# A change to a kernel

A Trainium2 kernel in raw Bass. Each change is traced through the code before it is run; then its result is given, and at the end why.

## The inputs

From the reference program:

~~~python
D_MODEL = 1024
BATCH = 1
SEQ = 2048
DEPTH = 1
DEC_BATCH = 1
DEC_SEQ = 32
PAST_LEN = 1024
CHUNK = 64
MIX_WIDTH = D_MODEL
D_POOL = MIX_WIDTH // 2
POOL_WINDOWS = (2, 4, 8, 16)
POOL_GROUPS = len(POOL_WINDOWS)
POOL_GC = D_POOL // POOL_GROUPS
POOL_HIST = max(POOL_WINDOWS) - 1
D_ATTN = MIX_WIDTH - D_POOL
HEAD_DIM = 64
N_HEADS = D_ATTN // HEAD_DIM
N_KV_HEADS = 2
KV_GROUP = N_HEADS // N_KV_HEADS
N_IDX_HEADS = 8
D_IDX = 32
TOPK_MAX = 256
Q_BLOCK = 128
NUM_BUCKETS = 32
MAX_DISTANCE = 1024
EPS = 1e-6
ATTN_SCALE = HEAD_DIM ** -0.5
INDEX_SCALE = (D_IDX ** -0.5) * (N_IDX_HEADS ** -0.5)
_IN_SIZES = (D_POOL, D_POOL, N_HEADS * HEAD_DIM, N_KV_HEADS * HEAD_DIM, N_KV_HEADS * HEAD_DIM,
             N_IDX_HEADS * D_IDX, D_IDX, N_IDX_HEADS, D_ATTN)
IN_COLS = sum(_IN_SIZES)
_SPLITS = tuple(int(s) for s in np.cumsum(_IN_SIZES)[:-1])
kernel_name = "hybrid_pool_dsa_streaming_step"
_drawn_inputs = setup_inputs
def setup_inputs(seed: int = 0) -> dict:
    key = jax.random.key(seed)
    ks = jax.random.split(key, 16)
    f32 = jnp.float32
    return {
        "x_prompt": jax.random.normal(ks[0], (BATCH, SEQ, D_MODEL), f32),
        "x_sample": jax.random.normal(ks[1], (DEC_BATCH, DEC_SEQ, D_MODEL), f32),
        "cache_k": jax.random.normal(ks[2], (DEPTH, DEC_BATCH, PAST_LEN, N_KV_HEADS, HEAD_DIM), f32),
        "cache_v": jax.random.normal(ks[3], (DEPTH, DEC_BATCH, PAST_LEN, N_KV_HEADS, HEAD_DIM), f32),
        "cache_kidx": jax.random.normal(ks[4], (DEPTH, DEC_BATCH, PAST_LEN, D_IDX), f32),
        "state_pool": jax.random.normal(ks[5], (DEPTH, DEC_BATCH, POOL_HIST, D_POOL), f32),
        "rel_bias": 0.5 * jax.random.normal(ks[6], (NUM_BUCKETS, N_HEADS), f32),
        "g_pre": 1.0 + 0.01 * jax.random.normal(ks[7], (DEPTH, D_MODEL), f32),
        "w_in": jax.random.normal(ks[8], (DEPTH, D_MODEL, IN_COLS), f32) * D_MODEL ** -0.5,
        "w_pool": jax.random.normal(ks[9], (DEPTH, POOL_GROUPS, POOL_GC, POOL_GC), f32) * POOL_GC ** -0.5,
        "pool_scale": 1.0 + 0.01 * jax.random.normal(ks[10], (DEPTH, D_POOL), f32),
        "w_out": jax.random.normal(ks[11], (DEPTH, MIX_WIDTH, D_MODEL), f32) * MIX_WIDTH ** -0.5,
        "g_post": 1.0 + 0.01 * jax.random.normal(ks[12], (DEPTH, D_MODEL), f32),
    }
def setup_inputs(seed=0):
    import zlib
    import numpy as np
    out = dict(_drawn_inputs(seed))
    spreads = {}
    factors = {}
    for name, (base, spread) in spreads.items():
        noise = np.random.default_rng([zlib.crc32(name.encode()), seed]).standard_normal(out[name].shape)
        drawn = base * np.exp(spread * noise) if base else spread * noise
        out[name] = __import__('jax').numpy.asarray(drawn.astype(out[name].dtype))
    for name, factor in factors.items():
        out[name] = (out[name] * factor).astype(out[name].dtype)
    return out
~~~

## The kernel

This version passes the check below. Parts that the changes do not touch are left out, as marked.

~~~python
from contextlib import ExitStack
import numpy as np
import concourse.bass as bass
from concourse import mybir
ALU = mybir.AluOpType
ACT = mybir.ActivationFunctionType
AX = mybir.AxisListType
F32 = mybir.dt.float32
F32R = mybir.dt.float32r
BF16 = mybir.dt.bfloat16
F16 = mybir.dt.float16
I32 = mybir.dt.int32
U32 = mybir.dt.uint32
P = 128
D = 1024
DC = D // P
SEQ, DEC, PAST = 2048, 32, 1024
CHUNK = 64
NPT = SEQ // P
ST = NPT
NT = NPT + 1
TOKENS = NT * P
DPOOL, NG = 512, 4
HIST = 15
UOFF = 16
NH, HD, NKV, GRP = 8, 64, 2, 4
NIH, DI = 8, 32
TOPK = 256
NBUCKETS = 32
EPS = 1e-6
ATTN_SCALE = HD ** -0.5
INDEX_SCALE = (DI ** -0.5) * (NIH ** -0.5)
C_U, C_GA, C_Q, C_K, C_V, C_QI, C_KI, C_WI, C_GB = 0, 512, 1024, 1536, 1664, 1792, 2048, 2080, 2088
COLS = 2600
BASE = {"GB": C_GB, "Q": C_Q, "GA": C_GA, "U": C_U}
FIRST_ORDER = [(kind, g) for g in range(4) for kind in ("GB", "Q", "GA", "U")]
LAST_ORDER = [(kind, g) for g in range(4) for kind in ("U", "GA")] + [(kind, g) for g in range(4) for kind in ("GB", "Q")]
GROUP = DC * P
TMW = C_GB - C_K
BIAS_TILES = 6
BIAS_W = BIAS_TILES * P
GLEN = BIAS_W + P - 1
MASKED = -1e30
UNSEEN = -2.0
LEAST = -3e38
ZOOM_AT = 16
ALL_ROUNDS = 26
EXPONENT = 0x7F800000
INVERSE = float(254 << 23)
MAGIC = float(0x5F3759DF)
EARLY = range(TOPK // P, 6)
SEARCH_PIECES = [(r, r + 2) for r in range(0, ALL_ROUNDS, 2)]
BLOCKS = [(0, 4), (4, 4), (8, 4), (12, 2), (14, 3)]
SHARES = {4: [4, 4, 4, 4], 2: [8, 8], 3: [3, 3, 10]}
def key_tiles(t):
    return t + 1 if t < NPT else PAST // P + 1
def place_of(t):
    return t if t < NPT else PAST // P
def score_chunks(t):
    n = key_tiles(t) * P
    return [(a, min(a + 1024, n)) for a in range(0, n, 1024)]
# ... lines 62 to 64 left out
    def scale(n):
        while unscaled and n:
            steps.append(("WG", *unscaled.pop(0)))
            n -= 1
# ... lines 69 to 71 left out
    def spread(k):
        for _ in range(min(k, len(pending))):
            steps.append(pending.pop(0))
    def project(step, left):
        k = -(-len(pending) // left) if left > 0 else 0
        pieces = [pending.pop(0) for _ in range(min(k, len(pending), 2 * DC if step[0] == "TM" else DC))]
        aside = [short.pop(0) for _ in range(min(len(short), 2))]
        for i, piece in enumerate(aside):
            pieces.insert((i + 1) * (len(pieces) + len(aside) - i) // (len(aside) + 1) if pieces else i, piece)
        inside[step] = pieces
        steps.extend(pieces)
        steps.append(step)
    def seek():
        if seeking:
            steps.append(seeking.pop(0))
            if steps[-1][0] == "SM" and seeking:
                steps.append(seeking.pop(0))
    windows, short = [], []
    def pool_part():
        while windows:
            steps.append(("PD", *windows[0]))
            short.append(("PL", *windows.pop(0)))
    def transposes(t):
        short.extend(("TR", t, part) for part in range(3))
    def settle():
        while short:
            steps.append(short.pop(0))
    def scores(t):
        return [("I", t, h, c) for c in range(len(score_chunks(t))) for h in range(NIH)] if t >= TOPK // P else []
# ... lines 101 to 103 left out
        todo = [(k, b, g) for k, g in (LAST_ORDER if last else FIRST_ORDER)]
# ... lines 105 to 167 left out
def number(steps):
    fa, fg, fd, fi = {}, {}, {}, {}
    for s in steps:
        k = s[0]
        if k == "H":
            fa["H", s[1], 0] = len(fa)
            fa["H", s[1], 1] = len(fa)
        elif k == "TM":
            fa["TM", s[1], 0] = len(fa)
            fa["TM", s[1], 1] = len(fa)
        elif k in ("Q", "U"):
            fa[s] = len(fa)
        elif k in ("GB", "GA"):
            fg[s] = len(fg)
        elif k in ("TR", "PL", "CK", "HIST", "NP"):
            fd[s] = len(fd)
        elif k == "I":
            fi[s] = len(fi)
    return fa, fg, fd, fi
def build(nc, A):
    ctx = ExitStack()
    with ctx:
        keep = {}
        def sb(stack, name, shape, dt):
            return stack.enter_context(nc.sbuf_tensor(name, shape, dt))
        def sem(name):
            return ctx.enter_context(nc.semaphore(name))
        def dram(name, shape, dt=F32):
            return nc.dram_tensor(name, shape, dt, kind="Internal").ap()
        q_dram = [dram(f"q_{part}_scratch", (P, NT, GRP, P)) for part in ("high", "low")]
        gb_dram = dram("gb_scratch", (P, GRP, TOKENS))
        ma_dram = dram("ma_scratch", (P, NG, TOKENS))
        s_dram = dram("s_scratch", (NT, P, SEQ))
        m_dram = dram("mask_scratch", (EARLY[-1] + 1, P, SEQ), BF16)
        g_dram = dram("bias_scratch", (NH, P, GLEN))
        k_dram = dram("sample_keys_scratch", (NKV, P, PAST + P))
        identf = sb(ctx, "identf", [P, P], F32)
        identb = sb(ctx, "identb", [P, P], BF16)
        onesb = sb(ctx, "onesb", [P, P], BF16)
        k2 = [sb(ctx, f"k2_{kv}", [P, SEQ], F32R) for kv in range(NKV)]
        home = sb(ctx, "home", [P, 16 * GROUP + DC * TMW], F32)
        loaded = {name: ctx.enter_context(nc.semaphore(name)) for name in ("eb_in", "v_in", "S_in0")}
        xs_at = nc.sbuf_base
        xs = sb(ctx, "xs", [P, 3, D], F32)
        first_q = [nc.alloc_sbuf_tensor_at(f"first_q{i}", [P, NKV, GRP, P], F32R, offset=xs_at + 4 * D * i)
                   for i in range(3)]
        loaded |= {name: ctx.enter_context(nc.semaphore(name)) for name in ("qh_in0", "qh_in1", "ql_in0")}
        unit = sb(ctx, "unit", [P, NT], F32)
        banks = [ctx.enter_context(nc.psum_tensor(f"bank{i}", [P, 512], F32)) for i in range(4)]
        wide = [ctx.enter_context(nc.psum_tensor(f"wide{i}", [P, 1024], F32)) for i in range(2)]
        phase1(nc, A, sb, sem, identf, identb, onesb, k2, home, loaded, unit, xs, first_q, banks, wide, q_dram, gb_dram,
               ma_dram, s_dram, m_dram, g_dram, k_dram)
        phase2(nc, A, sb, sem, identf, identb, onesb, k2, home, loaded, unit, xs, first_q, banks, wide, q_dram, gb_dram,
               ma_dram, s_dram, m_dram, g_dram, k_dram)
def inverse_root(dve, done, n, ms, y, tmp, ss, scale):
    dve.tensor_scalar(ms, ss, scale, EPS, ALU.mult, ALU.add).then_inc(done, 1)
    n += 1
    dve.wait_ge(done, n)
    dve.tensor_scalar(y.bitcast(I32), ms.bitcast(I32), -0.5, MAGIC, ALU.mult, ALU.add).then_inc(done, 1)
    n += 1
    for _ in range(3):
        dve.wait_ge(done, n)
        dve.tensor_tensor(tmp, y, ms, ALU.mult).then_inc(done, 1)
        n += 1
        dve.wait_ge(done, n)
        dve.scalar_tensor_tensor(tmp, tmp, -0.5, y, ALU.mult, ALU.mult).then_inc(done, 1)
        n += 1
        dve.wait_ge(done, n)
        dve.scalar_tensor_tensor(y, tmp, 1.5, y, ALU.add, ALU.mult).then_inc(done, 1)
        n += 1
    dve.wait_ge(done, n)
    return n
class Search:
    def __init__(self, sb, st, tiles, keys):
        self.above = sb(st, f"above{keys}", [P, keys], BF16)
        self.reach = sb(st, f"reach{keys}", [P, keys], BF16)
        self.cand, self.cnt, self.side, self.room, self.lo, self.hi = (
            sb(st, f"search{keys}_{i}", [P, tiles], F32) for i in range(6))
def half_width(r):
    return 2.0 ** -r
def normalise(dve, done, n, B, scores, units):
    for s, unit in zip(scores, units):
        dve.tensor_scalar(s, s, unit, None, ALU.mult).then_inc(done, 1)
    dve.memset(B.cand[:, 0:len(scores)], 0.0).then_inc(done, 1)
    return n + len(scores) + 1
def recentre(dve, done, n, B, scores):
    m = len(scores)
    dve.wait_ge(done, n)
    for i, s in enumerate(scores):
        dve.tensor_scalar(s, s, B.cand[:, i:i + 1], None, ALU.subtract).then_inc(done, 1)
    dve.wait_ge(done, n + m)
    dve.memset(B.cand[:, 0:m], 0.0).then_inc(done, 1)
    return n + m + 1
# ... lines 261 to 278 left out
def choose(dve, done, n, B, i, s):
    def link(ins):
        nonlocal n
        ins.then_inc(done, 1)
        n += 1
    half = half_width(ALL_ROUNDS - 1)
    col = slice(i, i + 1)
    w = s.shape[1]
    dve.wait_ge(done, n)
    link(dve.tensor_scalar(B.lo[:, col], B.cand[:, col], half, None, ALU.subtract))
    link(dve.tensor_scalar(B.hi[:, col], B.cand[:, col], half, None, ALU.add))
    dve.wait_ge(done, n)
    link(dve.tensor_scalar(B.above[:, 0:w], s, B.hi[:, col], None, ALU.is_gt, ALU.add, accum_out=B.cnt[:, col]))
    link(dve.tensor_scalar(B.reach[:, 0:w], s, B.lo[:, col], None, ALU.is_ge))
    dve.wait_ge(done, n)
    link(dve.tensor_scalar(B.room[:, col], B.cnt[:, col], -1.0, float(TOPK), ALU.mult, ALU.add))
    link(dve.tensor_tensor_scan(s, B.reach[:, 0:w], B.above[:, 0:w], 0.0, ALU.add, ALU.subtract))
    link(dve.tensor_tensor(B.above[:, 0:w], B.reach[:, 0:w], B.above[:, 0:w], ALU.add))
    dve.wait_ge(done, n)
    link(dve.scalar_tensor_tensor(B.reach[:, 0:w], s, B.room[:, col], B.above[:, 0:w],
                                  ALU.is_gt, ALU.is_ge))
    dve.wait_ge(done, n)
    return n
def homes(home):
    EB = home[:, 0:6 * GROUP].rearrange("p (h n) -> p h n", h=NH)
    S0 = home[:, 6 * GROUP:8 * GROUP]
    wout = home[:, 8 * GROUP:16 * GROUP].rearrange("p (c n) -> p c n", c=DC)
    vx = home[:, 16 * GROUP:16 * GROUP + NPT * 3 * HD].rearrange("p (j a d) -> p j a d", j=NPT, a=3)
    ma = home[:, 16 * GROUP + NPT * 3 * HD:16 * GROUP + NPT * 3 * HD + 2 * NG * P]\
        .rearrange("p (i g n) -> p i g n", i=2, g=NG)
    return EB, S0, wout, vx, ma
def load_q_tile(sp, out, part, t, came):
    both = part[:, t].rearrange("(k d) j n -> d k (j n)", k=NKV)
    for half in range(2):
        sp.dma_start(out[half * HD:(half + 1) * HD].rearrange("p k j n -> p k (j n)"), both).then_inc(came, 16)
def phase1(nc, A, sb, sem, identf, identb, onesb, k2, home, loaded, unit, xs, first_q, banks, wide, q_dram, gb_dram, ma_dram,
           s_dram, m_dram, g_dram, k_dram):
    steps, inside = phase1_steps()
    in_projection = {piece for pieces in inside.values() for piece in pieces}
    fa, fg, fd, fi = number(steps)
    norm_order = {s[1]: i for i, s in enumerate(x for x in steps if x[0] == "N")}
    pool_order = {s[1:]: i for i, s in enumerate(x for x in steps if x[0] == "PL")}
    with ExitStack() as st:
        WT = home[:, 16 * GROUP:16 * GROUP + DC * TMW].rearrange("p (c n) -> p c n", c=DC)
        WG = {part: home[:, i * GROUP:(i + 1) * GROUP].rearrange("p (c n) -> p c n", c=DC)
# ... lines 324 to 344 left out
        S = sb(st, "S", [P, 2, 1024], F32)
# ... lines 346 to 349 left out
        U = sb(st, "U", [P, NG, UOFF + 512], F32)
        win = sb(st, "win", [P, 2, UOFF + 512], F32)
        B = Search(sb, st, 1, key_tiles(EARLY[-1]) * P)
# ... lines 353 to 356 left out
        G = sb(st, "G", [NH, GLEN], F32)
# ... lines 358 to 405 left out
        def width(b):
            return BLOCKS[b][1] * P if b < len(BLOCKS) - 1 else 2 * P + DEC
        def span(b):
            return width(b) if b < len(BLOCKS) - 1 else 2 * P + UOFF + DEC
        def place_in_block(t):
            return P * (t - max(t0 for t0, _ in BLOCKS if t0 <= t))
        def index_keys(t):
            return kiT if t < NPT else kiTs
        chunk_order = {(t, c): i for i, (t, c) in enumerate(
            (t, c) for t in range(TOPK // P, NT) for c in range(len(score_chunks(t))))}
        def chunks_to(t):
            return sum(len(score_chunks(u)) for u in range(TOPK // P, t + 1))
        def stores_of(i, n):
            return 16 * len(range(i, n, 2))
        with nc.Block() as block:
            @block.sync
            def _(sp):
                def load_x(i, t):
                    if i >= 3:
                        prev = [u for u in norm_order if norm_order[u] == i - 3][0]
                        sp.wait_ge(fa_full, fa["H", prev, 1] + 1)
                    if t == ST:
                        sp.wait_ge(x_zeroed, 1)
                        sp.dma_start(xs[0:DEC, i % 3, :], A["x_sample"][0]).then_inc(x_in[i % 3], 16)
                    else:
                        sp.dma_start(xs[:, i % 3, :], A["x_prompt"][0, t * P:(t + 1) * P, :]).then_inc(x_in[i % 3], 16)
# ... lines 432 to 461 left out
                def load_ck(j):
                    if j >= 2:
                        sp.wait_ge(ck_split, j - 1)
                    sp.dma_start(ck[:, j % 2, :], A["cache_k"][0, 0, j * P:(j + 1) * P].rearrange("t k d -> t (k d)"))\
                      .then_inc(ck_in[j % 2], 16)
                load_ck(0)
                load_ck(1)
                def store_keys(j):
                    sp.wait_ge(kst_full, j + 1)
                    sp.dma_start(k_dram[:, :, j * P:(j + 1) * P].rearrange("k p n -> p k n"), kst[:, j % 2])\
                      .then_inc(ks_out[j % 2], 16)
# ... lines 473 to 587 left out
            def _(pool):
# ... lines 589 to 598 left out
                for s in steps:
# ... lines 600 to 604 left out
                    elif s[0] == "PD":
                        b, g = s[1:]
                        w = 2 << g
                        T = span(b)
# ... lines 609 to 652 left out
            def _(act):
                def bias_row():
                    act.wait_ge(g_full, 1)
                    act.wait_ge(nfar_done, 1)
                    act.activation(G[:, 0:512], banks[2][0:NH, :], ACT.Exp, bias=nfar[:]).then_inc(g_exp, 1)
                    act.activation(G[:, 512:GLEN], banks[3][0:NH, 0:GLEN - 512], ACT.Exp, bias=nfar[:])\
                       .then_inc(g_exp, 1)
                def store_parts(j):
                    if j >= 2:
                        act.wait_ge(ks_out[j % 2], 16 * (j // 2))
                    return act.activation(kst[:, j % 2].rearrange("p k n -> p (k n)"), banks[3][:, 0:NKV * P], ACT.Copy)\
                              .then_inc(kst_full, 1)
                def turn(k):
                    if k - 1 in low_parts:
                        act.wait_ge(fa_free, k)
                low_parts = {fa[x] for x in steps if x[0] == "Q"}
                for s in steps:
# ... lines 670 to 716 left out
                    elif s[0] == "U":
# ... lines 718 to 723 left out
                        if b == len(BLOCKS) - 1:
                            act.activation(U[:, g, 2 * UOFF + 2 * P:2 * UOFF + 2 * P + DEC], banks[k % 2][:, 2 * P:T], ACT.Copy)
                            T = 2 * P
                        act.activation(U[:, g, UOFF:UOFF + T], banks[k % 2][:, 0:T], ACT.Copy).then_inc(fa_free, 1)
                    elif s[0] in ("GB", "GA"):
                        k = fg[s]
                        T = width(s[1])
# ... lines 731 to 785 left out
            def _(pe):
                def fa_bank(key):
                    k = fa[key]
                    if k >= 2:
                        pe.wait_ge(fa_free, k - 1)
                    return banks[k % 2]
                def fd_bank(key):
                    k = fd[key]
                    if k >= 1:
                        pe.wait_ge(fd_free, k)
                    else:
                        pe.wait_ge(g_exp, 2)
                    return banks[3]
                def contract(out, stationary, moving, pieces=(), by_row_block=None):
                    for c in range(DC):
                        if by_row_block is not None:
                            pe.wait_ge(by_row_block, c + 1)
                        mm = pe.matmul(out, stationary(c), moving(c), start=(c == 0), stop=(c == DC - 1))
                        if c < DC - 1:
                            for piece in pieces[c * len(pieces) // (DC - 1):(c + 1) * len(pieces) // (DC - 1)]:
                                if piece[0] == "I":
                                    score(*piece)
                                else:
                                    aside(*piece)
                    return mm
                def score(_, t, h, c):
                    k = fi["I", t, h, c]
                    a, b = score_chunks(t)[c]
                    if k >= 2:
                        pe.wait_ge(fi_free, k - 1)
                    pe.wait_ge(fd_free, fd["TR", t, 2] + 1)
                    for x in range(a, b, 512):
                        y = min(x + 512, b)
                        mm = pe.matmul(wide[k % 2][:, x - a:y - a], qiT[:, t % 2, h, :], index_keys(t)[:, x:y],
                                       start=True, stop=True)
                    mm.then_inc(fi_full, 1)
                def aside(*s):
# ... lines 823 to 845 left out
                    elif s[0] == "PL":
                        b, g = s[1:]
                        T = width(b)
# ... lines 849 to 852 left out
                        if b == len(BLOCKS) - 1:
                            pe.matmul(bank[:, 2 * P:T], wpool[:, g, :], fin[:, 2 * P + UOFF:2 * P + UOFF + DEC], start=True,
                                      stop=True)
                            T = 2 * P
# ... lines 857 to 862 left out
                for s in steps:
# ... lines 864 to 883 left out
                    elif s[0] in ("Q", "GA", "U", "GB"):
                        b, g = s[1:]
                        T = width(b)
# ... lines 887 to 918 left out
            def _(dve):
                n = 0
                splits = 0
                def split_high(parts, src):
                    dve.tensor_copy(parts[:, :, 0, :].bitcast(F32R), src).then_inc(dve_chain, 1)
                def split_low(parts, src):
                    return dve.tensor_tensor(parts[:, :, 1, :], src, parts[:, :, 0, :], ALU.subtract)
                for s in steps:
# ... lines 927 to 1000 left out
                    elif s[0] in ("GB", "GA"):
                        k = fg[s]
                        T = width(s[1])
# ... lines 1004 to 1032 left out
                    elif s[0] == "I":
# ... lines 1034 to 1042 left out
                        if h == 0:
                            dve.tensor_scalar(row, relu[:, k % 2, 0:b - a], w, None, ALU.mult).then_inc(relu_used, 1)
                            continue
                        dve.wait_ge(relu_used, k)
# ... lines 1047 to 1058 left out
                        if c:
                            dve.tensor_tensor(peak[:, 0:1], peak[:, 0:1], peak[:, 1:2], ALU.max).then_inc(dve_chain, 1)
                            n += 1
                            dve.wait_ge(dve_chain, n)
                        dve.tensor_scalar(unit[:, t:t + 1], peak[:, 0:1], 1e-20, None, ALU.max).then_inc(dve_chain, 1)
                        dve.tensor_scalar(small[:, 3:4], peak[:, 0:1], 1e-20, UNSEEN, ALU.max, ALU.mult)\
                           .then_inc(dve_chain, 1)
                        n += 2
                        dve.wait_ge(dve_chain, n)
                        bits = unit[:, t:t + 1].bitcast(I32)
                        dve.tensor_scalar(bits, bits, EXPONENT, None, ALU.bitwise_and).then_inc(dve_chain, 1)
                        n += 1
                        dve.wait_ge(dve_chain, n)
                        dve.tensor_scalar(bits, bits, -1.0, INVERSE, ALU.mult, ALU.add).then_inc(dve_chain, 1)
                        n += 1
                        blind, x = (slice(0, CHUNK), b - CHUNK) if t < NPT else (slice(0, P), PAST + DEC)
                        unseen = S[blind, i % 2, x - a:b - a]
                        dve.tensor_scalar(unseen, unseen, 0.0, small[blind, 3:4], ALU.mult, ALU.add).then_inc(s_ready, 1)
def phase2(nc, A, sb, sem, identf, identb, onesb, k2, home, loaded, unit, xs, first_q, banks, wide, q_dram, gb_dram, ma_dram,
           s_dram, m_dram, g_dram, k_dram):
    def chunks(t):
        n = key_tiles(t) * P
        return [(a, min(a + 512, n)) for a in range(0, n, 512)]
    def near(t, kt):
        return place_of(t) - kt < BIAS_TILES
    fx, fl, near_count = {}, {}, {}
# ... lines 1085 to 1089 left out
        for kv in range(NKV):
# ... lines 1091 to 1094 left out
    def jobs(t):
        return [(t, kv, kt) for kv in range(NKV) for kt in range(key_tiles(t))] if 0 <= t < NT else []
    def last_fl(t, kv=NKV - 1):
        return fl[t, kv, key_tiles(t) - 1]
    def last_fx(t):
        return fx[t, NH - 1, len(chunks(t)) - 1]
    max_banks = [banks[0][:], banks[1][:], wide[1][:, 512:1024]]
    def maxima_of(t):
        return [(t, h, c) for h in range(NH) for c in range(len(chunks(t)))] if 0 <= t < NT else []
    NSK = PAST // P + 1
    FIRST = EARLY[-1] + 1
    HALVED = 1 + 3 * ZOOM_AT
    def searched(t):
        return FIRST <= t < NT
    def sslot(t):
        return (t - FIRST) % 3
    def in_order(*series):
        placed = []
        for s, (items, first, last) in enumerate(series):
            for i, x in enumerate(items):
                placed.append((first + (last - first) * i / max(len(items), 1), s, i, x))
        return [x for *_, x in sorted(placed, key=lambda e: e[:3])]
    def pe_step(t):
        before = t - 2 if 0 <= t - 2 < NT else None
        outs = [("O", before, i, c) for i in range(2) for c in range(DC)]
        outs = outs if before is not None else []
        return in_order(([("A", *j) for j in jobs(t)], 0.0, 1.0),
                        ([("M", *m) for m in maxima_of(t + 1)], 0.08, 0.78),
                        (outs[:8], 0.04, 0.46), (outs[8:], 0.54, 0.98))
    def dve_step(t):
        u = t + 2
        rounds = [("R", u, r) for r in range(ZOOM_AT, ALL_ROUNDS)] if searched(u) else []
        return in_order((rounds, 0.0, 0.8), ([("M", *m) for m in maxima_of(t + 1)], 0.08, 0.78),
                        ([("I", t - 1)] if 0 <= t - 1 < NT else [], 0.2, 0.2),
                        ([("P", t - 3)] if 0 <= t - 3 < NT else [], 0.5, 0.5),
                        ([("S", t + 1)] if 0 <= t + 1 < NT else [], 0.79, 0.79),
                        ([("C", u)] if searched(u) else [], 0.9, 0.9))
    def act_step(t):
        u = t + 3
        pieces = []
        if searched(u):
            pieces = [("N", u)]
            for r in range(ZOOM_AT):
                pieces += [("K", u, r), ("T", u, r)]
        return in_order(([("E", *j) for j in jobs(t)], 0.0, 1.0), (pieces, 0.02, 0.96),
                        ([("Y", t - 2, 0)] if 0 <= t - 2 < NT else [], 0.5, 0.5),
                        ([("Y", t - 2, 1)] if 0 <= t - 2 < NT else [], 1.0, 1.0))
    with ExitStack() as st:
# ... lines 1143 to 1147 left out
        S = [S0, S1[:, 0, :], S1[:, 1, :]]
        B = Search(sb, st, 1, SEQ)
        mask = sb(st, "mask", [P, 3, SEQ], BF16)
# ... lines 1151 to 1159 left out
        E = sb(st, "E", [P, 4, GRP, P], F32)
        shift = sb(st, "shift", [P, 2, NH, P], BF16)
        osum = sb(st, "osum", [P, 2, 512], F32)
        den = sb(st, "den", [P, 2, 512], F32)
        yT = sb(st, "yT", [P, 2, 4, P], F32)
        sq = sb(st, "sq", [P, 512], BF16)
        mxp = sb(st, "mxp", [P, NH, 4], F32)
        nmax = sb(st, "nmax", [P, NH], F32)
        ss2 = sb(st, "ss2", [P, NT, 2], F32)
        root = sb(st, "root", [P, 4], F32)
        osb = sb(st, "osb", [P, 2, D], F32)
        eb_in, v_in = loaded["eb_in"], loaded["v_in"]
        wout_in = sem("wout_in")
# ... lines 1173 to 1177 left out
        S_used = sem("S_used")
# ... lines 1179 to 1187 left out
        mask_done = sem("mask_done")
        plain_mask = sem("plain_mask")
        fx_full, fx_free = sem("fx_full"), sem("fx_free")
        shift_done = sem("shift_done")
        fl_full, fl_free = sem("fl_full"), sem("fl_free")
        biased = sem("biased")
        pv_step = sem("pv_step")
        sums_out, recip_done = sem("sums_out"), sem("recip_done")
        mean_done, yT_done = sem("mean_done"), sem("yT_done")
        o_full, o_free = sem("o_full"), sem("o_free")
        post_done = sem("post_done")
        res_done = sem("res_done")
        with nc.Block() as block:
            @block.sync
            def _(sp):
                def load_S(t):
                    if not searched(t):
                        return
                    if t >= FIRST + 3:
                        sp.wait_ge(S_used, t - FIRST - 2)
                    n = key_tiles(t) * P
                    sp.dma_start(S[sslot(t)][:, 0:n], s_dram[t, :, 0:n]).then_inc(S_in[sslot(t)], 16)
                def load_mask(t):
                    if t in EARLY:
                        if t >= 3:
                            sp.wait_ge(fl_full, last_fl(t - 3) + 1)
                        n = key_tiles(t) * P
                        sp.dma_start(mask[:, t % 3, 0:n], m_dram[t, :, 0:n]).then_inc(mask_in[t % 3], 16)
                def load_high(t):
                    if t < NT:
                        if t >= 3:
                            sp.wait_ge(fl_full, last_fl(t - 3) + 1)
                        load_q_tile(sp, qh[t % 3][:].bitcast(F32), q_dram[0], t, qh_in[t % 3])
                def load_low(t):
                    if t < NT:
                        if t >= 2:
                            sp.wait_ge(fl_full, last_fl(t - 2) + 1)
                        load_q_tile(sp, ql[t % 2][:].bitcast(F32), q_dram[1], t, ql_in[t % 2])
                load_mask(2)
                load_high(2)
                def load_out_weights(i):
                    sp.dma_start(home[:, (8 + 4 * i) * GROUP:(12 + 4 * i) * GROUP],
                                 A["w_out"][:, 4 * i * GROUP:4 * (i + 1) * GROUP]).then_inc(wout_in, 16)
                for t in range(NT + 3):
                    if t >= 1:
                        load_low(t + 1)
                        load_high(t + 2)
# ... lines 1235 to 1242 left out
                    if 0 <= b < NT:
                        if b >= 2:
                            sp.wait_ge(o_full, 2 * (b - 1))
                        sp.dma_start(ma[:, b % 2], ma_dram[:, :, b * P:(b + 1) * P]).then_inc(ma_in[b % 2], 16)
                    if t == 1:
                        load_S(FIRST + 1)
                        load_S(FIRST + 2)
                        load_out_weights(1)
                        sp.dma_start(gpost[:], A["g_post"].broadcast_to([P, D])).then_inc(gpost_in, 16)
                    if t + 4 >= FIRST + 3:
                        load_S(t + 4)
                    if t >= 3:
                        b = t - 3
                        sp.wait_ge(res_done, b + 1)
                        if b < NPT:
                            sp.dma_start(A["y_prompt"][0, b * P:(b + 1) * P, :], osb[:, b % 2, :])\
                              .then_inc(y_out[b % 2], 16)
                        else:
# ... lines 1261 to 1266 left out
                    if t == 4:
                        sp.wait_ge(vx_set, 2)
                        for kv in range(NKV):
                            sp.dma_start(k2s[kv][:].bitcast(F32), k_dram[kv]).then_inc(ks_in, 16)
                            sp.dma_start(vxs[:, 0:PAST // P, 2 * kv, :],
                                         A["cache_v"][0, 0, :, kv].rearrange("(j p) d -> p j d", p=P))\
                              .then_inc(ks_in, 16)
                            sp.dma_start(vxs[0:DEC, PAST // P, 2 * kv, :], A["new_v_sample"][0, 0, :, kv])\
                              .then_inc(ks_in, 16)
                    load_mask(t + 3)
                for i in range(2):
                    sp.wait_ge(y_out[i], 16 * len(range(i, NT, 2)))
            @block.gpsimd
            def _(pool):
                def mean(t):
                    pool.wait_ge(recip_done, t + 1)
                    pool.tensor_tensor(osum[:, t % 2], osum[:, t % 2], den[:, t % 2], ALU.mult)\
                        .then_inc(mean_done, 1)
                    pool.wait_ge(gb_in[t % 2], 16 * (t // 2 + 1))
                    if t >= 2:
                        pool.wait_ge(o_full, 2 * (t - 1))
                    pool.wait_ge(mean_done, t + 1)
                    pool.tensor_tensor(yT[:, t % 2].rearrange("p j n -> p (j n)"), osum[:, t % 2], gb[:, t % 2],
                                       ALU.mult).then_inc(yT_done, 1)
                def residual(t):
                    r = P if t < NPT else DEC
                    pool.wait_ge(xr_in, 16 * (t + 1))
                    pool.wait_ge(post_done, t + 1)
                    pool.tensor_tensor(osb[0:r, t % 2, :], osb[0:r, t % 2, :], xr[0:r, :], ALU.add)\
                        .then_inc(res_done, 1)
                for t in range(TOPK // P):
                    n = key_tiles(t) * P
                    pool.memset(mask[:, t, 0:n], 0.0).then_inc(plain_mask, 1)
                    pool.wait_ge(plain_mask, 2 * t + 1)
                    pool.memset(mask[0:CHUNK, t, n - CHUNK:n], MASKED).then_inc(plain_mask, 1)
                pool.memset(vx[:, :, 1, :], 2.0).then_inc(vx_set, 1)
                for t in range(FIRST, NT):
                    pool.memset(enough[:, t:t + 1], key_tiles(t) * P - 2.0 * TOPK + 1.5).then_inc(enough_set, 1)
                pool.memset(vxs[:], 2.0).then_inc(vx_set, 1)
                pool.wait_ge(eb_in, 16)
                for t in range(NT + 3):
                    todo = jobs(t)
                    for i in range(len(todo) + 1):
                        if i == len(todo) // 3 and 0 <= t - 1 < NT:
                            mean(t - 1)
                        if i == 2 * len(todo) // 3:
                            if t - 3 >= 0:
                                residual(t - 3)
                        if i < len(todo) and near(t, todo[i][2]):
                            _, kv, kt = todo[i]
                            k = fl[t, kv, kt]
                            off = (place_of(t) - kt) * P
                            pool.wait_ge(fl_free, k + 1)
                            pool.tensor_tensor(E[:, k % 4], E[:, k % 4],
                                               EB[:, kv * GRP:(kv + 1) * GRP, off:off + P], ALU.mult)\
                                .then_inc(biased, 1)
            @block.scalar
            def _(act):
                def take_sums(t, kv):
                    act.wait_ge(pv_step, last_fl(t, kv) + 1)
                    if t >= 2:
                        act.wait_ge(yT_done, t - 1)
                    own = slice(kv * HD, (kv + 1) * HD)
                    other = slice((1 - kv) * HD, (2 - kv) * HD)
                    act.activation(osum[own, t % 2], wide[0][own, kv * 512:(kv + 1) * 512], ACT.Copy)\
                       .then_inc(sums_out, 1)
                    act.activation(den[own, t % 2], wide[0][other, kv * 512:(kv + 1) * 512], ACT.Copy)\
                       .then_inc(sums_out, 1)
                load_q_tile(act, ql[1][:].bitcast(F32), q_dram[1], 1, ql_in[1])
                def halved_by(t, r, part):
                    return HALVED * (t - FIRST) + 1 + 3 * r + part
                act.wait_ge(enough_set, NT - FIRST)
                waiting = []
                for t in range(NT + 2):
                    for kind, *at in act_step(t):
                        if kind == "N":
                            u = at[0]
                            s = S[sslot(u)][:, 0:key_tiles(u) * P]
                            act.wait_ge(S_in[sslot(u)], 16 * ((u - FIRST) // 3 + 1))
                            act.activation(s, s, ACT.Copy, scale=unit[:, u:u + 1]).then_inc(halved, 1)
                        elif kind == "K":
# ... lines 1348 to 1357 left out
                        elif kind == "T":
                            u, r = at
                            if r == 0 and u >= FIRST + 2:
                                act.wait_ge(cand_taken, u - FIRST - 1)
                            act.wait_ge(halved, halved_by(u, r, 1))
                            act.activation(act_side[:], act_sum[:], ACT.Sign, bias=enough[:, u:u + 1])\
# ... lines 1364 to 1381 left out
                        else:
                            _, kv, kt = at
                            k = fl[t, kv, kt]
                            act.wait_ge(fl_full, k + 1)
                            if k >= 4:
                                act.wait_ge(pv_step, k - 3)
                            act.activation(E[:, k % 4], banks[2 + k % 2][:].rearrange("p (j n) -> p j n", j=GRP),
                                           ACT.Exp).then_inc(fl_free, 1)
                            while waiting and last_fl(*waiting[0]) <= k - 2:
                                take_sums(*waiting.pop(0))
                            if kt == key_tiles(t) - 1:
# ... lines 1393 to 1397 left out
            def _(pe):
# ... lines 1399 to 1411 left out
                def logits(t, kv, kt):
                    k = fl[t, kv, kt]
                    if kv == 0 and kt == 0:
                        pe.wait_ge(ql_in[t % 2], 32 * (t // 2 + 1))
                        pe.wait_ge(shift_done, t + 1)
                    if k >= 2:
                        pe.wait_ge(fl_free, k - 1)
# ... lines 1419 to 1425 left out
                    pe.matmul(bank, onesb[:], shift[:, t % 2, kv * GRP:(kv + 1) * GRP], start=False, stop=True)\
                      .then_inc(fl_full, 1)
                def weighted_values(t, kv, kt):
                    k = fl[t, kv, kt]
# ... lines 1430 to 1433 left out
                    if kt == 0 and t >= 1:
                        pe.wait_ge(sums_out, 4 * (t - 1) + 2 * (kv + 1))
                    if k == 0:
                        pe.wait_ge(v_in, 32)
                        pe.wait_ge(vx_set, 1)
                    values = vx if t < NPT else vxs
                    pe.matmul(wide[0][:, kv * 512:(kv + 1) * 512],
                              values[:, kt, kv:kv + 2, :].rearrange("p a d -> p (a d)"),
                              E[:, k % 4].rearrange("p j n -> p (j n)"), start=(kt == 0),
                              stop=(kt == key_tiles(t) - 1)).then_inc(pv_step, 1)
                def output(t, i, c):
                    if i == 0 and c == 0:
# ... lines 1446 to 1473 left out
            def _(dve):
                n = 0
                def link(ins):
                    nonlocal n
                    ins.then_inc(dk, 1)
                    n += 1
                def continue_search(u):
                    nonlocal n
                    dve.wait_ge(halved, HALVED * (u - FIRST + 1))
                    dve.tensor_scalar(B.cand[:], minus_cand[:, u % 2:u % 2 + 1], -1.0, None, ALU.mult)\
                       .then_inc(cand_taken, 1)
                    dve.wait_ge(cand_taken, u - FIRST + 1)
                def set_mask(u):
                    nonlocal n
                    w = key_tiles(u) * P
                    if u > FIRST:
                        dve.wait_ge(mask_done, u - FIRST)
                    n = choose(dve, dk, n, B, 0, S[sslot(u)][:, 0:w])
                    dve.wait_ge(fl_full, last_fl(u - 3) + 1)
                    dve.tensor_scalar(mask[:, u % 3, 0:w], B.reach[:, 0:w], MASKED, None, ALU.mult)\
                       .then_inc(mask_done, 1)
                    dve.memset(B.room[:], 0.0).then_inc(S_used, 1)
                def maximum(t, h, c):
                    if h == 0 and c == 0:
                        if t < TOPK // P:
                            dve.wait_ge(plain_mask, 2 * (t + 1))
                        elif t in EARLY:
                            dve.wait_ge(mask_in[t % 3], 16 * ((t - EARLY[0]) // 3 + 1))
                        else:
                            dve.wait_ge(mask_done, t - FIRST + 1)
                    k = fx[t, h, c]
                    a, b = chunks(t)[c]
                    dve.wait_ge(fx_full, k + 1)
                    if k >= 2:
                        dve.wait_ge(fx_free, k - 1)
                    dve.tensor_tensor_reduce(junk[:, k % 2, 0:b - a], max_banks[k % 3][:, 0:b - a], mask[:, t % 3, a:b],
                                             1.0, LEAST, ALU.add, ALU.max, mxp[:, h, c:c + 1]).then_inc(fx_free, 1)
                def set_shift(t):
                    dve.wait_ge(fx_free, last_fx(t) + 1)
                    link(dve.tensor_reduce(nmax[:], mxp[:, :, 0:len(chunks(t))], AX.X, ALU.max, negate=True))
                    dve.wait_ge(dk, n)
                    if t >= 2:
                        dve.wait_ge(fl_full, last_fl(t - 2) + 1)
                    for h in range(NH):
                        ins = dve.tensor_scalar(shift[:, t % 2, h, :], identb[:], nmax[:, h:h + 1], None, ALU.mult)
                    ins.then_inc(shift_done, 1)
                def invert_sums(t):
                    dve.wait_ge(sums_out, 4 * (t + 1))
                    dve.reciprocal(den[:, t % 2], den[:, t % 2]).then_inc(recip_done, 1)
                def post_norm(t):
                    nonlocal n
                    dve.wait_ge(o_free, 4 * (t + 1))
                    link(dve.tensor_tensor(root[:, 3:4], ss2[:, t, 0:1], ss2[:, t, 1:2], ALU.add))
                    dve.wait_ge(dk, n)
                    n = inverse_root(dve, dk, n, root[:, 0:1], root[:, 1:2], root[:, 2:3], root[:, 3:4], 1.0 / D)
                    dve.wait_ge(gpost_in, 16)
                    dve.scalar_tensor_tensor(osb[:, t % 2], osb[:, t % 2], root[:, 1:2], gpost[:], ALU.mult, ALU.mult)\
                       .then_inc(post_done, 1)
# ... lines 1532 to 1548 left out
INPUTS = ["x_prompt", "x_sample", "cache_k", "cache_v", "cache_kidx", "state_pool", "rel_bias", "g_pre", "w_in",
          "w_pool", "pool_scale", "w_out", "g_post"]
OUTPUTS = {
# ... lines 1552 to 1577 left out
    def ordered(columns):
        return columns.reshape(1, D, NKV, GRP, HD).transpose(0, 1, 3, 2, 4).reshape(1, D, NH * HD)
    def by_partition(rows):
        return rows.reshape(DC, P, -1).transpose(1, 0, 2).reshape(P, -1)
# ... lines 1582 to 1589 left out
def program(nc, arrays):
    A = {n: nc.dram_tensor(n, a.shape, mybir.dt.from_np(a.dtype), kind="ExternalInput").ap() for n, a in arrays.items()}
    for n, shape in OUTPUTS.items():
        A[n] = nc.dram_tensor(n, shape, F32, kind="ExternalOutput").ap()
    build(nc, A)
def kernel(**inputs):
    import concourse.bacc as bacc
    from concourse.bass_utils import run_bass_kernel_spmd
    nc = bacc.Bacc("TRN2", target_bir_lowering=False, num_devices=1, dynamic_dma_scratch_size=1024)
    arrays = layout(inputs)
    program(nc, arrays)
    r = run_bass_kernel_spmd(nc, [arrays], core_ids=[0])
    return tuple(r.results[0][n] for n in OUTPUTS)
~~~

## The check

Each version is built for the chip and then run in the instruction-level simulator with its race detector on. The run must end, and the outputs must be finite and agree with the reference within bounds. A version can fail by a data race, a semaphore race, a deadlock, NaN or inf, wrong values, a read of memory that it has not written, or a refusal by the build. The simulator fills memory that was never written with NaN and refuses most reads of bytes that still belong to an earlier tile. The race detector takes semaphore waits and drains, with what follows from them, as order. Queue order serves between TensorE's matmuls and transposes, except in the row-tile case below; on another engine it does not order a compute instruction's write after an earlier compute instruction's read, whatever the distance. It also counts as data races, when nothing orders them, two engines on one PSUM bank and 32-partition quadrant, reads included; two matmuls from different row tiles of one tiling mode into one bank and quadrant; and two Pool instructions in which different Q7 cores both read or both write the same 16 partitions, the cores being counted from each operand's start partition. A wait on an engine's compute instruction covers its earlier compute instructions. Most reads of SBUF or PSUM bytes last written under another tensor's name are refused, padding included.

## Change 1, to the kernel above

~~~diff
--- before.py
+++ after.py
@@ -201,6 +201,7 @@
         m_dram = dram("mask_scratch", (EARLY[-1] + 1, P, SEQ), BF16)
         g_dram = dram("bias_scratch", (NH, P, GLEN))
         k_dram = dram("sample_keys_scratch", (NKV, P, PAST + P))
+        r_dram = dram("reciprocal_scratch", (2, NKV, 1, GRP * P))
         identf = sb(ctx, "identf", [P, P], F32)
         identb = sb(ctx, "identb", [P, P], BF16)
         onesb = sb(ctx, "onesb", [P, P], BF16)
@@ -216,9 +217,9 @@
         banks = [ctx.enter_context(nc.psum_tensor(f"bank{i}", [P, 512], F32)) for i in range(4)]
         wide = [ctx.enter_context(nc.psum_tensor(f"wide{i}", [P, 1024], F32)) for i in range(2)]
         phase1(nc, A, sb, sem, identf, identb, onesb, k2, home, loaded, unit, xs, first_q, banks, wide, q_dram, gb_dram,
-               ma_dram, s_dram, m_dram, g_dram, k_dram)
+               ma_dram, s_dram, m_dram, g_dram, k_dram, r_dram)
         phase2(nc, A, sb, sem, identf, identb, onesb, k2, home, loaded, unit, xs, first_q, banks, wide, q_dram, gb_dram,
-               ma_dram, s_dram, m_dram, g_dram, k_dram)
+               ma_dram, s_dram, m_dram, g_dram, k_dram, r_dram)
 def inverse_root(dve, done, n, ms, y, tmp, ss, scale):
     dve.tensor_scalar(ms, ss, scale, EPS, ALU.mult, ALU.add).then_inc(done, 1)
     n += 1
@@ -312,7 +313,7 @@
     for half in range(2):
         sp.dma_start(out[half * HD:(half + 1) * HD].rearrange("p k j n -> p k (j n)"), both).then_inc(came, 16)
 def phase1(nc, A, sb, sem, identf, identb, onesb, k2, home, loaded, unit, xs, first_q, banks, wide, q_dram, gb_dram, ma_dram,
-           s_dram, m_dram, g_dram, k_dram):
+           s_dram, m_dram, g_dram, k_dram, r_dram):
     steps, inside = phase1_steps()
     in_projection = {piece for pieces in inside.values() for piece in pieces}
     fa, fg, fd, fi = number(steps)
@@ -1075,7 +1076,7 @@
                         unseen = S[blind, i % 2, x - a:b - a]
                         dve.tensor_scalar(unseen, unseen, 0.0, small[blind, 3:4], ALU.mult, ALU.add).then_inc(s_ready, 1)
 def phase2(nc, A, sb, sem, identf, identb, onesb, k2, home, loaded, unit, xs, first_q, banks, wide, q_dram, gb_dram, ma_dram,
-           s_dram, m_dram, g_dram, k_dram):
+           s_dram, m_dram, g_dram, k_dram, r_dram):
     def chunks(t):
         n = key_tiles(t) * P
         return [(a, min(a + 512, n)) for a in range(0, n, 512)]
@@ -1104,6 +1105,7 @@
     NSK = PAST // P + 1
     FIRST = EARLY[-1] + 1
     HALVED = 1 + 3 * ZOOM_AT
+    FOLDED = range(4, NPT - 1)
     def searched(t):
         return FIRST <= t < NT
     def sslot(t):
@@ -1125,7 +1127,7 @@
         u = t + 2
         rounds = [("R", u, r) for r in range(ZOOM_AT, ALL_ROUNDS)] if searched(u) else []
         return in_order((rounds, 0.0, 0.8), ([("M", *m) for m in maxima_of(t + 1)], 0.08, 0.78),
-                        ([("I", t - 1)] if 0 <= t - 1 < NT else [], 0.2, 0.2),
+                        ([("I", t - 1)] if 0 <= t - 1 < NT else [], *((0.45, 0.45) if t - 1 in FOLDED else (0.2, 0.2))),
                         ([("P", t - 3)] if 0 <= t - 3 < NT else [], 0.5, 0.5),
                         ([("S", t + 1)] if 0 <= t + 1 < NT else [], 0.79, 0.79),
                         ([("C", u)] if searched(u) else [], 0.9, 0.9))
@@ -1163,6 +1165,7 @@
         den = sb(st, "den", [P, 2, 512], F32)
         yT = sb(st, "yT", [P, 2, 4, P], F32)
         sq = sb(st, "sq", [P, 512], BF16)
+        folded = sb(st, "folded", [P, 2, NH], F32)
         mxp = sb(st, "mxp", [P, NH, 4], F32)
         nmax = sb(st, "nmax", [P, NH], F32)
         ss2 = sb(st, "ss2", [P, NT, 2], F32)
@@ -1193,6 +1196,8 @@
         biased = sem("biased")
         pv_step = sem("pv_step")
         sums_out, recip_done = sem("sums_out"), sem("recip_done")
+        folded_in = [sem(f"folded_in{i}") for i in range(2)]
+        folded_out, spread_in = sem("folded_out"), sem("spread_in")
         mean_done, yT_done = sem("mean_done"), sem("yT_done")
         o_full, o_free = sem("o_full"), sem("o_free")
         post_done = sem("post_done")
@@ -1225,6 +1230,19 @@
                         load_q_tile(sp, ql[t % 2][:].bitcast(F32), q_dram[1], t, ql_in[t % 2])
                 load_mask(2)
                 load_high(2)
+                def fold(t):
+                    i, turn = t % 2, t - FOLDED[0]
+                    sp.wait_ge(sums_out, 4 * (t + 1))
+                    for kv in range(NKV):
+                        sp.dma_start(folded[kv * HD:(kv + 1) * HD, i],
+                                     den[kv * HD:kv * HD + 1, i].rearrange("p (a n) -> p a n", a=HD))\
+                          .then_inc(folded_in[i], 16)
+                    sp.wait_ge(recip_done, t + 1)
+                    sp.dma_start(r_dram[i].rearrange("k o (a n) -> (k o a) n", a=HD), folded[:, i]).then_inc(folded_out, 16)
+                    sp.wait_ge(folded_out, 16 * (turn + 1))
+                    for kv in range(NKV):
+                        sp.dma_start(den[kv * HD:(kv + 1) * HD, i], r_dram[i, kv].broadcast_to([HD, GRP * P]))\
+                          .then_inc(spread_in, 16)
                 def load_out_weights(i):
                     sp.dma_start(home[:, (8 + 4 * i) * GROUP:(12 + 4 * i) * GROUP],
                                  A["w_out"][:, 4 * i * GROUP:4 * (i + 1) * GROUP]).then_inc(wout_in, 16)
@@ -1251,6 +1269,8 @@
                         sp.dma_start(gpost[:], A["g_post"].broadcast_to([P, D])).then_inc(gpost_in, 16)
                     if t + 4 >= FIRST + 3:
                         load_S(t + 4)
+                    if t - 1 in FOLDED:
+                        fold(t - 1)
                     if t >= 3:
                         b = t - 3
                         sp.wait_ge(res_done, b + 1)
@@ -1279,7 +1299,10 @@
             @block.gpsimd
             def _(pool):
                 def mean(t):
-                    pool.wait_ge(recip_done, t + 1)
+                    if t in FOLDED:
+                        pool.wait_ge(spread_in, 32 * (t - FOLDED[0] + 1))
+                    else:
+                        pool.wait_ge(recip_done, t + 1)
                     pool.tensor_tensor(osum[:, t % 2], osum[:, t % 2], den[:, t % 2], ALU.mult)\
                         .then_inc(mean_done, 1)
                     pool.wait_ge(gb_in[t % 2], 16 * (t // 2 + 1))
@@ -1304,10 +1327,18 @@
                     pool.memset(enough[:, t:t + 1], key_tiles(t) * P - 2.0 * TOPK + 1.5).then_inc(enough_set, 1)
                 pool.memset(vxs[:], 2.0).then_inc(vx_set, 1)
                 pool.wait_ge(eb_in, 16)
+                def scale_mask(u):
+                    w = key_tiles(u) * P
+                    pool.wait_ge(S_used, u - FIRST + 1)
+                    pool.wait_ge(fl_full, last_fl(u - 3) + 1)
+                    pool.tensor_scalar(mask[:, u % 3, 0:w], B.reach[:, 0:w], MASKED, 1.0, ALU.mult, ALU.mult)\
+                        .then_inc(mask_done, 1)
                 for t in range(NT + 3):
+                    if searched(t + 1):
+                        scale_mask(t + 1)
                     todo = jobs(t)
                     for i in range(len(todo) + 1):
-                        if i == len(todo) // 3 and 0 <= t - 1 < NT:
+                        if i == (2 if t - 1 in FOLDED else 1) * len(todo) // 3 and 0 <= t - 1 < NT:
                             mean(t - 1)
                         if i == 2 * len(todo) // 3:
                             if t - 3 >= 0:
@@ -1489,9 +1520,6 @@
                     if u > FIRST:
                         dve.wait_ge(mask_done, u - FIRST)
                     n = choose(dve, dk, n, B, 0, S[sslot(u)][:, 0:w])
-                    dve.wait_ge(fl_full, last_fl(u - 3) + 1)
-                    dve.tensor_scalar(mask[:, u % 3, 0:w], B.reach[:, 0:w], MASKED, None, ALU.mult)\
-                       .then_inc(mask_done, 1)
                     dve.memset(B.room[:], 0.0).then_inc(S_used, 1)
                 def maximum(t, h, c):
                     if h == 0 and c == 0:
@@ -1514,12 +1542,16 @@
                     dve.wait_ge(dk, n)
                     if t >= 2:
                         dve.wait_ge(fl_full, last_fl(t - 2) + 1)
-                    for h in range(NH):
-                        ins = dve.tensor_scalar(shift[:, t % 2, h, :], identb[:], nmax[:, h:h + 1], None, ALU.mult)
-                    ins.then_inc(shift_done, 1)
+                    dve.tensor_tensor(shift[:, t % 2], identb[:].rearrange("p (a n) -> p a n", a=1).broadcast_to([P, NH, P]),
+                                      nmax[:].rearrange("p (h n) -> p h n", n=1).broadcast_to([P, NH, P]), ALU.mult)\
+                       .then_inc(shift_done, 1)
                 def invert_sums(t):
-                    dve.wait_ge(sums_out, 4 * (t + 1))
-                    dve.reciprocal(den[:, t % 2], den[:, t % 2]).then_inc(recip_done, 1)
+                    if t in FOLDED:
+                        dve.wait_ge(folded_in[t % 2], 32 * (1 + (t - FOLDED[0]) // 2))
+                        dve.reciprocal(folded[:, t % 2], folded[:, t % 2]).then_inc(recip_done, 1)
+                    else:
+                        dve.wait_ge(sums_out, 4 * (t + 1))
+                        dve.reciprocal(den[:, t % 2], den[:, t % 2]).then_inc(recip_done, 1)
                 def post_norm(t):
                     nonlocal n
                     dve.wait_ge(o_free, 4 * (t + 1))
~~~

### Trace

1. The hunks in order.
- `r_dram` is added: DRAM, (2, 2, 1, 512), passed to both phases.
- `FOLDED = range(4, 15)`, tiles 4 to 14. DVE item `("I", t - 1)` moves from 0.2 to 0.45 for them.
- `folded` is added, [128, 2, 8] F32, 64 bytes per partition, with semaphores `folded_in[2]`, `folded_out`, `spread_in`.
- SP gets `fold(t - 1)`, after `load_S(t + 4)` and before the `res_done` wait.
- Pool `mean` waits on `spread_in` for folded tiles and runs at 2/3 of the jobs. Pool gets `scale_mask(t + 1)` at the head of step t.
- DVE `set_mask` loses the `fl_full` wait and the mask write.
- `set_shift` becomes one `tensor_tensor` with two broadcast inputs. `invert_sums` works on `folded` for folded tiles.

2. Values of the fold. `take_sums` copies `wide[0][other]` into `den[own]`. The stationary operand is [v0, 2.0] for kv 0 and [2.0, v1] for kv 1, so all 64 rows of `den[own]` are equal and row `kv * HD` stands for them. `folded[kv*64 + a]` receives columns 8a to 8a+7. `r_dram[i]` viewed as `(k o a) n` has row kv*64+a at offset kv*512+8a, which is the same order. The broadcast of `r_dram[i, kv]`, [1, 512] to [64, 512], restores the columns. The values match the old reciprocal.

3. Shapes. The source of the first DMA is [1, 64, 8] and its destination [64, 8], 512 elements each. The partition axis of the source is dim 0 with one partition, and the later dims stay inside that row, as the Trainium skill's rule on partitions coming from dim 0 requires. The destination steps partitions in its own dim 0. Whether the builder minds the extra unit dim is not visible; nothing printed says that it refuses it. The other two DMAs agree as [128, 8] and [64, 512].

4. Semaphore counts. For t=4, `folded_in[0]` must reach 32*(1+0)=32; t=5 uses `folded_in[1]`, 32; t=6 needs 64; t=14 needs 32*6=192, after six tiles 4, 6, ..., 14. `folded_out` needs 16 at t=4 and 176 at t=14. `spread_in` needs 32 and 352. `recip_done` gets one increment per tile in either branch, so t+1 holds. The full counts are awaited, which is what the Trainium skill on DMA completion demands.

5. Can `spread_in` be met by the next tile's increments? Mean(t) sits in Pool step t+1 at i=2*len//3. For t=4 the jobs number 12, so i=8; for t=14 they number 32, so i=21. The last job of tile t+1 (kv 1, last kt) is near and is multiplied after mean(t) on Pool. Sums of t+1 need `pv_step` for that job, whose matmul reads the biased E; its wait on `biased` lies in the omitted lines of `weighted_values`. The passing kernel needs that order. Then `sums_out` leads to `fold(t+1)`. So tile t+1's spread comes after Pool's wait.

6. Reuse of slots. `folded[:, i]` for t+2 is written after SP waited `recip_done` and `folded_out` for t. `r_dram[i]` for t+2 is written after mean(t), which waited for the spread reads. `den[:, i]` for t+2 is written by Act after `yT_done >= t+1`, hence after mean(t) and its `spread_in` wait. The spread's own write over `den` follows the row reads, since `recip_done` follows `folded_in`. At t=15 the in-place branch resumes, and Act's `yT_done >= 14` covers mean(13), the last user of slot 1. These chains are complete.

7. Could the fold deadlock SP? At loop t=5, SP needs `sums_out` 20, raised by Act early in step 5: `take_sums(4, 1)` fires once k-2 reaches its last job. It needs `yT_done` 3, mean(2), finished in Pool step 3. Then `recip_done` 5 comes from DVE at 0.45 of step 5. Before that, DVE needs maxima of tile 6, whose mask comes from Pool at the head of step 5. SP's earlier `load_S(9)` has t=9=FIRST+3 and waits `S_used >= 1`, raised in DVE step 4. After the fold, SP waits `res_done` 3: residual(2) at Pool i=8, behind mean(4), which needs only the spreads already issued. `post_done` for tile 2 is at DVE 0.5, behind I at 0.45. A middle trip, t=10: `load_S(14)` waits `S_used >= 6`, tile 11, at DVE step 9, 0.9; nothing loops. The omitted SP lines before the fold load further buffers; their waits are not shown.

8. Could the later mean stall others? PE outputs of tile t-2 in step t need mean(t-2), from Pool step t-1. Act sums of t-1 need mean(t-3). Neither needs mean(t-1). Pool's multiplications before i=2/3 precede its `spread_in` wait, and E of those jobs can flow. DVE stopped at 0.45 holds back PE only past a few maxima, while sums of t-1 require only the first jobs of step t. No cycle.

9. `scale_mask(u)` on Pool. For u=6 it runs at step 5, `S_used >= 1`, and `fl_full` past tile 3. `choose` ends with a wait on its last link, so the memset with `S_used` follows the completed `B.reach`. Mask slot 0 was last read by DVE in maxima of tile 3, before that memset, and by PE in tile 3's logits, covered by `fl_full`. For u=16, step 15, slot 1, tile 13: same form. Readers: DVE waits `mask_done >= t - FIRST + 1`, then PE waits `shift_done`. All eleven masks (u = 6 to 16) are issued, so the last wait, 11, is met.

10. Does DVE overwrite `B.reach` while Pool reads it? `choose(u+1)` is behind `mask_done >= u+1-FIRST`. The rounds of u+1 start at the head of DVE step u-1, the same time as Pool's read, without that wait. Whether they write `B.reach` depends on `halve`, which is left out. The existing wait immediately before `choose` points to `choose` as the first writer of `reach`, though the self-wait on `cand_taken` would also have hidden such a write. It stays open, unsupported by a shown line.

11. The removed `fl_full` wait on DVE: `set_shift(t)` keeps its own wait for tile t-2, which guards `shift`. The mask's wait moved with the write. Cycle check of `scale_mask`: Pool step t head waits DVE step t-1 at 0.9, which needs mask t from Pool step t-1 and PE work of step t-1. It is a forward order.

12. Operands. Pool `tensor_scalar` has bf16 SBUF in and out with two immediates; reach 0 or 1 gives 0 or -1e30. `set_shift` reads identb [P, 8, 128] with step 0 over heads and nmax with step 0 over columns, both starting at partition 0. VectorE computes in fp32 internally, so the bf16 results equal the old ones. `nmax` is fenced by `dk`, and its next write follows self-waits on `fx_free`. All Pool additions start at partition 0, so cores match.

13. Space: 64 bytes of growth per partition. Weighing: every printed dependence closes. The riskiest new access is Pool's read of `B.reach`, closed against `choose` by `dve.wait_ge(mask_done, u - FIRST)`, with the omitted `halve` as residual doubt (a data race if it writes `reach`). The next doubt is the [1, 64, 8] shape. The forecast is a pass.

Verdict before the run: it passes the check (chance of passing: 75 in 100).

### Result

The version passed the check.

## Why change 1 passed

A near version deadlocked:

~~~text
DeadlockException: Deadlock detected!
simulate(): machine quiescent with 23 timeline(s) still parked — deadlock:
  Core 0: SP waits for PL, PL waits for SP.
  Core 0: SP is stuck at I-7180 (DMACopy, kernel.py:1276): res_done (Sem231) is 2 and must be >= 3. PL I-7567 (TensorTensor, kernel.py:1318) would add 1, but comes 4 instructions after I-7560, where PL is stuck; 14 more instructions would add to it.
  Core 0: PL
~~~

From that version to this one:

~~~diff
--- before.py
+++ after.py
@@ -1270,4 +1270,6 @@
                     if t + 4 >= FIRST + 3:
                         load_S(t + 4)
+                    if t - 1 in FOLDED:
+                        fold(t - 1)
                     if t >= 3:
                         b = t - 3
@@ -1293,6 +1295,4 @@
                               .then_inc(ks_in, 16)
                     load_mask(t + 3)
-                    if t - 1 in FOLDED:
-                        fold(t - 1)
                 for i in range(2):
                     sp.wait_ge(y_out[i], 16 * len(range(i, NT, 2)))
~~~

The fragile place is SP's order at t=5, the first folded trip. There `res_done` must reach 3 before SP stores tile 2. Pool raises it in `residual(2)`, issued at i=8 after `mean(4)`, and `mean(4)` now waits `spread_in >= 32`. Those 32 come only from the two broadcast DMAs in SP's `fold(4)`. The call `if t - 1 in FOLDED: fold(t - 1)` stands before `sp.wait_ge(res_done, b + 1)`, so the spreads are issued first and Pool goes on.

The near version has the same call after `load_mask(t + 3)`, past the `res_done` wait. Its message shows SP stuck with `res_done` "is 2 and must be >= 3" and PL stuck at I-7560, four instructions before I-7567, which would add the missing one. The message is cut before it names PL's wait; that it is `spread_in` in `mean(4)` is likely, and fits the code. The rule comes from the code and the message: an engine's later instruction cannot release a wait that its own earlier one depends on.

The fold's own waits also close: `sums_out` 20 comes from early jobs of step 5, and `recip_done` 5 from DVE at 0.45, ahead of `post_norm(2)` at 0.5. None of these needs `residual(2)`.

On a chip. No chip run of this version is shown, and a pass in the simulator leaves that open.

The trace in hindsight. The forecast was right. Step 7 decided it: it named `res_done` 3, put `residual(2)` at Pool i=8 behind `mean(4)`, and noted that this mean "needs only the spreads already issued". That is exactly the cycle of the near version. No step's conclusion proved false here, but the word "only" in step 7 is too strong: `mean(4)` also waits on `gb_in` and `o_full`. Step 10 rested on the left-out `halve` and guessed from the `mask_done` wait that `choose` is the first writer of `B.reach`; the pass with the race detector on shows no unordered access there, though not what `halve` writes. Step 3's doubt about the [1, 64, 8] source is settled for the builder. Step 5 leaned on the omitted lines of `weighted_values` and step 7 on omitted SP lines before the fold; the run ended without a fault from either.

To carry over. When a DMA queue takes over part of a computation between two other engines, list each wait that stands before the new DMAs on that queue. Check that none is released by an instruction issued behind the consumer of those DMAs.
